# A change to a kernel

A Trainium2 kernel in raw Bass. Each change is traced through the code before it is run; then its result is given, and at the end why.

## The inputs

From the reference program:

~~~python
D_MODEL = 1024
BATCH = 1
SEQ = 512
DEPTH = 2
RMS_EPS = 1e-6
D_FF = -(-8 * D_MODEL // (3 * 256)) * 256
GDN_HEADS = 4
GDN_HEAD_DIM = 128
GDN_WIDTH = GDN_HEADS * GDN_HEAD_DIM
GDN_CONV = 4
GDN_CHUNK = 64
NSA_HEADS = 8
NSA_HEAD_DIM = 64
NSA_GROUPS = 2
NSA_HPG = NSA_HEADS // NSA_GROUPS
NSA_WIDTH = NSA_HEADS * NSA_HEAD_DIM
NSA_KV_WIDTH = NSA_GROUPS * NSA_HEAD_DIM
CMP_LEN = 32
CMP_STRIDE = 16
CMP_HIDDEN = 256
SLC_LEN = 64
N_SELECT = 8
WINDOW = 512
NSA_QBLOCK = SLC_LEN
FORCED_SCORE = 1e6
NEG_INF = -1e30
D_MIX = GDN_WIDTH + NSA_WIDTH
IN_SPLITS = (GDN_WIDTH,) * 4 + (GDN_HEADS,) * 2 + (NSA_WIDTH,) + (NSA_KV_WIDTH,) * 6 + (3 * NSA_HEADS,)
IN_COLS = sum(IN_SPLITS)
NUM_BUCKETS = 32
REL_MAX_DIST = 128
RWKV_HEAD = 64
RWKV_HEADS = D_MODEL // RWKV_HEAD
DECAY_LORA = 64
AAA_LORA = 64
GATE_LORA = 160
RWKV_GN_EPS = 64e-5
kernel_name = 'hybrid_gdn_nsa_rwkv7_trunk'
~~~

The reference program's inputs, by name, type and shape:

~~~text
x: float32 [1, 512, 1024]
rel_bias: float32 [32, 8]
final_norm: float32 [1024]
e_attn_norm: float32 [1, 1024]
e_w_in: float32 [1, 1024, 3360]
e_conv_w: float32 [1, 4, 1536]
e_a_log: float32 [1, 4]
e_dt_bias: float32 [1, 4]
e_gdn_norm: float32 [1, 128]
e_cmpk_pe: float32 [1, 32, 64]
e_cmpk_w1: float32 [1, 2048, 256]
e_cmpk_w2: float32 [1, 256, 64]
e_cmpv_pe: float32 [1, 32, 64]
e_cmpv_w1: float32 [1, 2048, 256]
e_cmpv_w2: float32 [1, 256, 64]
e_w_out: float32 [1, 1024, 1024]
e_ffn_norm: float32 [1, 1024]
e_ffn_gate: float32 [1, 1024, 2816]
e_ffn_up: float32 [1, 1024, 2816]
e_ffn_down: float32 [1, 2816, 1024]
o_attn_norm: float32 [1, 1024]
o_mu: float32 [1, 6, 1024]
o_w_r: float32 [1, 1024, 1024]
o_w_k: float32 [1, 1024, 1024]
o_w_v: float32 [1, 1024, 1024]
o_w_o: float32 [1, 1024, 1024]
o_w0: float32 [1, 1024]
o_w1: float32 [1, 1024, 64]
o_w2: float32 [1, 64, 1024]
o_a0: float32 [1, 1024]
o_a1: float32 [1, 1024, 64]
o_a2: float32 [1, 64, 1024]
o_g1: float32 [1, 1024, 160]
o_g2: float32 [1, 160, 1024]
o_k_k: float32 [1, 1024]
o_k_a: float32 [1, 1024]
o_r_k: float32 [1, 16, 64]
o_lnx_w: float32 [1, 1024]
o_lnx_b: float32 [1, 1024]
o_ffn_norm: float32 [1, 1024]
o_ffn_gate: float32 [1, 1024, 2816]
o_ffn_up: float32 [1, 1024, 2816]
o_ffn_down: float32 [1, 2816, 1024]
~~~

## The kernel

This version passes the check below. Parts that the changes do not touch are left out, as marked.

~~~python
import math
from contextlib import ExitStack
import concourse.bass as bass
from concourse import mybir
F32 = mybir.dt.float32
ALU = mybir.AluOpType
ACT = mybir.ActivationFunctionType
P = 128
SEQ = 512
D_MODEL = 1024
DT = D_MODEL // P
D_FF = 2816
# ... lines 13 to 17 left out
NH, ND = 8, 64
CMP_LEN, CMP_STRIDE = 32, 16
NCMP = SEQ // CMP_STRIDE - CMP_LEN // CMP_STRIDE + 1
RD = 64
EPITCH = SEQ // RD * (RD + 1)
UNIT = DT * P
# ... lines 24 to 26 left out
BIAS_LEN = 640
NEG = -1e30
DECAY = math.exp(-0.5)
# ... lines 30 to 45 left out
class Turns:
    def __init__(self, n):
        self.n, self.pos, self.used = n, 0, [0] * n
    def at(self, j, it=0, per=0):
        s = (self.pos + j) % self.n
        return s, self.used[s] + it * (per // self.n) + j // self.n
    def advance(self, m):
# ... lines 53 to 63 stand in the diff
        "wa_mm": ("o_sum", 4), "lora_mm": ("vtok_mm", 2), "bda": ("decay_row", 4), "bdb": ("decay_low", 4),
        "tok_out": ("decay_up", 4), "g_out": ("ktok_done", 4), "bdq": ("vnew_done", 4), "bdxt": ("turn_copied", 96),
        "bdu": ("exp_done", 96), "bdz": ("hid_done", 4), "y_out": ("blocks_done", 8),
    }
    def seen(name):
        return carried_on[name][1]
    def sig(name):
        name = carried_on.get(name, (name,))[0]
        if name not in sems:
            sems[name] = ctx.enter_context(nc.semaphore(name))
        return sems[name]
    def sb(name, cols):
        return ctx.enter_context(nc.sbuf_tensor(name, [P, cols], F32))
    with ctx:
# ... lines 78 to 86 left out
        norm_t = sb("norm_t", 2 * SEQ)[:, :].rearrange("p (s t) -> p s t", s=2)
        ARENA = 31000
        arena = sb("arena", ARENA)
        bank = [ctx.enter_context(nc.psum_tensor(f"bank{i}", [P, 512], F32)) for i in range(8)]
        def c(name):
            o, w = COLS[name]
            return con[:, o:o + w]
# ... lines 94 to 96 left out
        class Carve:
            def __init__(self, base, t=arena, top=ARENA):
                self.at, self.t, self.top = base, t, top
            def __call__(self, cols, shape=None):
                a = self.t[:, self.at:self.at + cols]
                self.at += cols
                assert self.at <= self.top, self.at
                return a if shape is None else a.rearrange("p (a b) -> p a b", a=shape)
# ... lines 105 to 140 left out
        R = Carve(0)
        g_a = R(DT * SEQ, DT)
# ... lines 143 to 145 left out
        a_a, v_a, r_a, k_a_ = (R(DT * SEQ, DT) for _ in range(4))
        mixb = R(DT * SEQ, DT)
        left = R.at
        L = Carve(left)
        padmask, hid_g1, hid_g2, hid_wa = L(EPITCH), L(SEQ), L(SEQ), L(SEQ)
        D = Carve(0, dring_t, 2 * D_FF)
        mixa = D(DT * SEQ, DT)
        kk_a = mixa
# ... lines 154 to 171 stand in the diff
            return con[:, o:o + 1]
        def width(u):
            qt = u // 3 % 4
            return P * (qt + 1) if u % 3 < 2 else P // CMP_STRIDE * qt + 7
        PB = (0, 1, 6, 7)
        rings = {e: (Turns(4), Turns(2), Turns(4)) for e in ("sp", "pe", "act", "dve")}
        def k8_product(pe, it, per, j, rhs, gate=None):
            ring, _, banks = rings["pe"]
            s, u = ring.at(j, it, per)
            b, w = banks.at(j, it, per)
# ... lines 182 to 184 left out
            for k in range(DT):
                if gate:
                    pe.wait_ge(sig(gate[0]), gate[1] + k + 1)
                mm = nc.tensor.matmul(bank[b][:, :], wring[:, s, k * P:(k + 1) * P], rhs[:, k, :],
                                      start=k == 0, stop=k == DT - 1)
            mm.then_inc(sig(f"unit_done{s}"), 1)
        def k8_result(eng, who, it, per, j):
            ring, _, banks = rings[who]
# ... lines 193 to 200 left out
        def down_product(pe, it, per, j, gate):
            _, ring, banks = rings["pe"]
# ... lines 203 to 206 left out
            for k in range(FT):
                pe.wait_ge(sig("ff_done"), gate + k + 1)
                mm = nc.tensor.matmul(bank[PB[b]][:, :], dring[:, s, k * P:(k + 1) * P], hidden[:, k, :],
                                      start=k == 0, stop=k == FT - 1)
            mm.then_inc(sig(f"down_done{s}"), 1)
# ... lines 212 to 218 left out
        def _(sp):
            sp.dma_start(x[:, :, :], xT).then_inc(sig("x_loaded"), 16)
            sp.dma_start(con[:, :], cpack).then_inc(sig("con_loaded"), 16)
            sp.dma_start(vec[:, :], vpack).then_inc(sig("vec_loaded"), 16)
            sp.dma_start(oh[0:33, :], onehot).then_inc(sig("onehot_loaded"), 16)
            ring, downs, _ = rings["sp"]
# ... lines 225 to 244 left out
            for j in range(4):
                sp.dma_start(wring[:, j, :], wk8[j, :, :]).then_inc(sig(f"w_full{j}"), 16)
            ring.advance(4)
            loaded[0] = 4
            def load_down(m):
# ... lines 250 to 252 left out
                sp.dma_start(dring[:, s, :], wdn[m, :, :]).then_inc(sig(f"d_full{s}"), 16)
# ... lines 254 to 267 left out
            for i in range(2):
                sp.wait_ge(sig("h_done"), 32 + 4 * i + 4)
                sp.dma_start(outT[:, 4 * i:4 * i + 4, :], ht[:, 4 * i:4 * i + 4, :]).then_inc(sig("stored"), 16)
            sp.wait_ge(sig("stored"), 32)
        @block.gpsimd
        def _(pool):
            pool.wait_ge(sig("bias_row"), 2)
            pool.dma_start(scratch, brow[0:NH, :]).then_inc(sig("row_stored"), 16)
# ... lines 276 to 289 left out
            def every_head(a):
                return a.unsqueeze(1).broadcast_to([P, GH, P])
            with pool.Fori(0, NCHUNK) as n:
                pool.wait_ge(sig("chunk_done"), n + 1)
                g_n = g_col[:, bass.ds(4 * n, 4)].unsqueeze(2).broadcast_to([P, GH, P])
                for dst, src in ((gbc, c("ones")), (gtg, c("gt")), (leg, c("le"))):
                    nc.gpsimd.tensor_tensor(dst, every_head(src), g_n, ALU.mult).then_inc(sig("g_spread"), 1)
                for dst, a in ((k_st, 4), (qst, 0), (v_st, 8)):
                    nc.gpsimd.tensor_copy(dst, proj[:, a:a + 4, bass.ds(CHUNK * n, CHUNK)]
                                          ).then_inc(sig("chunk_staged"), 1)
                pool.wait_ge(sig("qk_mm"), n + 1)
                pool.wait_ge(sig("decay_row"), n + 1)
                nc.gpsimd.tensor_tensor(qst, qst, egr, ALU.mult).then_inc(sig("q_decayed"), 1)
# ... lines 303 to 339 stand in the diff
                nc.scalar.activation(ht[:, 0:4, :], x[:, 0:4, :], ACT.Square).then_inc(sig("sq_a"), 1)
                act.wait_ge(sig("sum_done"), r + 1)
                nc.scalar.activation(norm_t[:, 0, :], bank[2][:, :], ACT.Sqrt, bias=eps(0),
                                     scale=1.0 / D_MODEL).then_inc(sig("rms_done"), 1)
            norm(0)
            with act.Fori(0, 3) as it:
                for j in range(4):
                    act.wait_ge(sig("conv_done"), it * 4 + j + 1)
                    nc.scalar.activation(proj[:, bass.ds(it * 4 + j, 1), :].rearrange("p a t -> p (a t)"),
                                         conv[j % 2], ACT.Silu).then_inc(sig("silu_done"), 1)
            skip("act", 12)
            for i in range(12, IN_UNITS):
                b = k8_result(act, "act", 0, 0, 0)
                skip("act", 1)
                fn, scale = (ACT.Silu, 1.0) if i < 16 else (ACT.Copy, ND ** -0.5 if i < 20 else 1.0)
# ... lines 355 to 357 left out
                act.sem_inc(sig(f"bank_free{b}"), 1)
            act.wait_ge(sig("small_done"), 1)
            nc.scalar.activation(tok[:, :, :], bank[2][:, 0:P].rearrange("p (a b) -> p a b", a=4),
                                 ACT.Copy).then_inc(sig("tok_done"), 1)
            for i in range(2):
                src = proj[:, 20 + i, :]
# ... lines 364 to 368 left out
            for i in range(NH):
                act.wait_ge(sig("bias_mm"), i + 1)
                nc.scalar.activation(bias[:, i, :], bank[4 + i % 4][:, :], ACT.Copy).then_inc(sig("bias_done"), 1)
# ... lines 372 to 375 left out
            nc.scalar.activation(pebias, bank[3][:, 0:4], ACT.Copy).then_inc(sig("pebias_done"), 1)
# ... lines 377 to 380 left out
            for i in range(2):
                act.wait_ge(sig("vtok_mm"), i + 1)
                nc.scalar.activation(vtok[:, 4 * i:4 * i + 4, :], bank[6 + i][:, :].rearrange("p (a b) -> p a b", a=4),
                                     ACT.Copy).then_inc(sig("vtok_done"), 1)
# ... lines 385 to 405 left out
            for i in range(4):
                act.wait_ge(sig("otok_turned"), i + 1)
                nc.scalar.activation(ht[:, 4 + i, :], bank[2 + i][:, :], ACT.Copy).then_inc(sig("mix_nsa"), 1)
# ... lines 409 to 411 left out
            nc.scalar.activation(gaux, gaux, ACT.Exp, scale=-1.0).then_inc(sig("g_step"), 1)
# ... lines 413 to 418 left out
            act.wait_ge(sig("g_sum_mm"), 1)
# ... lines 420 to 425 left out
            with act.Fori(0, NCHUNK) as n:
# ... lines 427 to 435 left out
                act.wait_ge(sig("ktok_mm"), n + 1)
# ... lines 437 to 465 left out
            def lora_results(fn, dst, bias=None):
                for m in range(DT):
                    b = k8_result_bank("act")
                    act.wait_ge(sig("lora_mm"), seen("lora_mm") + lora[0] + 1)
                    lora[0] += 1
                    nc.scalar.activation(dst[:, m, :], bank[b][:, :], fn,
                                         **({"bias": bias[:, m:m + 1]} if bias is not None else {})
                                         ).then_inc(sig("lora_out"), 1)
                    act.wait_ge(sig("lora_out"), lora[0])
                    act.sem_inc(sig(f"bank_free{b}"), 1)
            lora = [0]
            for i, (dst, rows) in enumerate(((hid_g1, P), (hid_g2, 32))):
                b = k8_result(act, "act", 0, 0, 0)
                skip("act", 1)
                nc.scalar.activation(dst[0:rows, :], bank[b][0:rows, :], ACT.Sigmoid).then_inc(sig("hid_g"), 1)
                act.wait_ge(sig("hid_g"), i + 1)
                act.sem_inc(sig(f"bank_free{b}"), 1)
            lora_results(ACT.Copy, g_a)
            rings["act"][0].advance(4)
            for i, fn in enumerate((ACT.Tanh, ACT.Copy)):
                b = k8_result_bank("act")
                act.wait_ge(sig("wa_mm"), seen("wa_mm") + i + 1)
# ... lines 488 to 490 left out
                act.sem_inc(sig(f"bank_free{b}"), 1)
                if i == 0:
                    lora_results(ACT.Sigmoid, k_a_, v("w0"))
                    act.wait_ge(sig("pads"), 1)
                    nc.scalar.activation(e_c[:, :, :, 1:], k_a_.rearrange("p m (c t) -> p m c t", t=RD), ACT.Exp,
                                         scale=-DECAY).then_inc(sig("decay_exp"), 1)
            lora_results(ACT.Sigmoid, a_a, v("a0"))
            with act.Fori(0, 2) as it:
                for j in range(4):
                    b = k8_result(act, "act", it, 4, j)
                    act.sem_inc(sig("carrier"), 1)
                    nc.scalar.activation(v_a[:, bass.ds(it * 4 + j, 1), :].rearrange("p a t -> p (a t)"),
                                         bank[b][:, :], ACT.Copy).then_inc(sig("v_out"), 1)
                    act.wait_ge(sig("v_out"), it * 4 + j + 1)
                    act.sem_inc(sig(f"bank_free{b}"), 1)
# ... lines 506 to 509 left out
            nc.scalar.activation(ei_c[:, :, :, 1:], k_a_.rearrange("p m (c t) -> p m c t", t=RD), ACT.Exp,
                                 scale=DECAY).then_inc(sig("decay_exp"), 1)
            act.wait_ge(sig("decay_exp"), 2)
            act.wait_ge(sig("mixed"), 48)
            for m in range(DT):
                b = k8_result(act, "act", 0, 0, 0)
                skip("act", 1)
                nc.scalar.activation(k_a_[:, m, :], bank[b][:, :], ACT.Copy).then_inc(sig("k_out"), 1)
                nc.scalar.activation(ht[:, m, :], bank[b][:, :], ACT.Square, scale=v("k_k")[:, m:m + 1]
                                     ).then_inc(sig("k_out"), 1)
                act.wait_ge(sig("k_out"), 2 * m + 2)
                act.sem_inc(sig(f"bank_free{b}"), 1)
                if m:
                    act.wait_ge(sig("ksum_mm"), seen("ksum_mm") + m)
                    nc.scalar.activation(ht[:, m - 1, :], bank[2 + (m - 1) % 4][:, :], ACT.Sqrt, bias=eps(1)
                                         ).then_inc(sig("k_root"), 1)
# ... lines 526 to 541 stand in the diff
                    for e in range(2):
# ... lines 543 to 561 stand in the diff
                for e in range(2):
                    half(bdU, u_c[RD * e:RD * e + RD, :, :], e, "bdu")
                act.wait_ge(sig("y_mm"), seen("y_mm") + n + 1)
# ... lines 565 to 576 stand in the diff
            for m in range(DT):
                act.wait_ge(sig("dev_mm"), seen("dev_mm") + m + 1)
                nc.scalar.activation(rsd[:, m, :], bank[4 + m % 2][:, :], ACT.Sqrt, bias=eps(2), scale=1.0 / RD
                                     ).then_inc(sig("dev_root"), 1)
# ... lines 581 to 588 left out
        def _(dve):
            nc.vector.sem_inc(sig("scored"), 2)
            nc.vector.sem_inc(sig("pv_read"), 1)
            nc.vector.sem_inc(sig("pair_done"), 1)
            nc.vector.sem_inc(sig("chunk_done"), 1)
            nc.vector.sem_inc(sig("ff_done"), 2)
            dve.wait_ge(sig("x_loaded"), 16)
            dve.wait_ge(sig("con_loaded"), 16)
            def norm(r):
# ... lines 598 to 600 left out
                nc.vector.reciprocal(norm_t[:, 1, :], norm_t[:, 0, :]).then_inc(sig("rrms_done"), 1)
# ... lines 602 to 611 left out
            with dve.Fori(0, 3) as it:
                for j in range(4):
# ... lines 614 to 626 left out
                    dve.sem_inc(sig(f"bank_free{b}"), 1)
# ... lines 628 to 633 left out
            with dve.Fori(0, 4) as j:
                dve.wait_ge(sig("staged"), 3 * j + 3)
                for u in range(24):
# ... lines 637 to 643 left out
                    dve.sem_inc(sig("carrier"), 1)
# ... lines 645 to 663 left out
                for br in range(3):
                    scale = rg.rearrange("p (a b) -> p a b", b=3)[:, :, br:br + 1].broadcast_to([P, 8, ND])
# ... lines 666 to 718 left out
                nc.vector.tensor_tensor(qk, heads(6), dup, ALU.mult).then_inc(sig("qk_done"), 1)
# ... lines 720 to 732 left out
                        nc.vector.tensor_tensor(xi, xi, heads(4), ALU.subtract).then_inc(sig("x_step"), 1)
                    nc.vector.tensor_tensor(xit, xit, heads(5), ALU.subtract).then_inc(sig("x_step"), 1)
# ... lines 735 to 771 left out
            def add_down(total):
                ring, banks = rings["dve"][1:]
                with dve.Fori(0, DT // 4) as it:
                    for j in range(4):
# ... lines 776 to 781 left out
                        dve.sem_inc(sig(f"bank_free{b}"), 1)
# ... lines 783 to 820 left out
            with dve.Fori(0, 2) as it:
                for j in range(4):
# ... lines 823 to 829 left out
                    dve.sem_inc(sig(f"bank_free{b}"), 1)
# ... lines 831 to 847 left out
            for m in range(DT):
                dve.wait_ge(sig("k_root"), m + 1)
                step(nc.vector.reciprocal(ht[:, m, :], ht[:, m, :]))
                nc.vector.tensor_scalar(norm_t[:, m % 2, :], a_a[:, m, :], -1.0, v("k_a")[:, m:m + 1], ALU.add, ALU.mult
                                        ).then_inc(sig("key_mod"), 1)
                step(nc.vector.scalar_tensor_tensor(ht[:, m, :], k_a_[:, m, :], v("k_k")[:, m:m + 1], ht[:, m, :],
                                                    ALU.mult, ALU.mult))
                dve.wait_ge(sig("key_mod"), m + 1)
                step(nc.vector.scalar_tensor_tensor(k_a_[:, m, :], norm_t[:, m % 2, :], 1.0, k_a_[:, m, :],
                                                    ALU.add, ALU.mult))
                step(nc.vector.tensor_tensor(a_a[:, m, :], a_a[:, m, :], ht[:, m, :], ALU.mult))
                step(nc.vector.tensor_tensor(chunked(k_a_, m), chunked(k_a_, m), ei_c[:, m, :, 1:], ALU.mult))
# ... lines 860 to 880 stand in the diff
                                            tiles(0)[RD * e:RD * e + RD, :, :], all_tiles("gt64", e), ALU.mult
# ... lines 882 to 887 stand in the diff
                    for e in range(2):
                        nc.vector.tensor_tensor(bdAK[RD * e:RD * e + RD, 4 * g:4 * g + 4, RD * e:RD * e + RD],
                                                kb[RD * e:RD * e + RD, :, 0:RD], all_tiles("lt64", e, 4), ALU.mult
                                                ).then_inc(sig("ak_out"), 1)
                    nc.vector.tensor_tensor(rk_c[:, 4 * g:4 * g + 4, :], kb[:, :, RD:], all_tiles("le64", None, 4),
# ... lines 893 to 920 stand in the diff
            for m in range(DT):
                dve.wait_ge(sig("mean_mm"), seen("mean_mm") + m + 1)
                nc.vector.scalar_tensor_tensor(mixb[:, m, :], bank[2 + m % 2][:, :], -1.0 / RD, kk_a[:, m, :],
                                               ALU.mult, ALU.add).then_inc(sig("centered"), 1)
            dve.wait_ge(sig("centered"), DT)
            dve.sem_inc(sig("y_read"), 8)
            for m in range(DT):
                dve.wait_ge(sig("bonus_mm"), seen("bonus_mm") + m + 1)
                nc.vector.tensor_tensor(v_a[:, m, :], bank[(0, 1)[m % 2]][:, :], v_a[:, m, :], ALU.mult
                                        ).then_inc(sig("bonus"), 1)
                dve.wait_ge(sig("dev_root"), m + 1)
                step(nc.vector.reciprocal(rsd[:, m, :], rsd[:, m, :]))
                step(nc.vector.tensor_tensor(mixb[:, m, :], mixb[:, m, :], rsd[:, m, :], ALU.mult))
                step(nc.vector.tensor_scalar(mixb[:, m, :], mixb[:, m, :], v("lnw")[:, m:m + 1], v("lnb")[:, m:m + 1],
# ... lines 935 to 940 stand in the diff
            gate_ups(1)
            add_down(4 * DT)
            norm(4)
        @block.tensor
        def _(pe):
            pe.wait_ge(sig("con_loaded"), 16)
            def norm_sum(r):
                for k in range(DT):
                    pe.wait_ge(sig("sq_a" if k < 4 else "sq_d"), r + 1)
                    mm = nc.tensor.matmul(bank[2][:, :], c("ones"), ht[:, k, :], start=k == 0, stop=k == DT - 1)
                mm.then_inc(sig("sum_done"), 1)
# ... lines 952 to 966 left out
            for t in range(4):
                for k in range(DT):
                    mm = nc.tensor.matmul(bank[2][:, 32 * t:32 * t + 32], ht[:, k, P * t:P * t + P], ws[:, k, :],
                                          start=k == 0, stop=k == DT - 1)
            mm.then_inc(sig("small_done"), 1)
# ... lines 972 to 982 left out
            for i in range(8):
                s, u = ring.at(0)
                pe.wait_ge(sig(f"w_full{s}"), 16 * (u + 1))
                for m in range(8):
# ... lines 987 to 991 left out
                    mm = nc.tensor.matmul(bank[3][:, i // 2:i // 2 + 1], w, pv[:, i // 4, tap:tap + 1],
                                          start=tap == 0, stop=tap == 15)
                mm.then_inc(sig(f"unit_done{s}"), 1)
# ... lines 995 to 1002 left out
            for g in range(2):
                for k in range(2):
                    mm = nc.tensor.matmul(bank[5][0:NCMP, 64 * g:64 * g + 64],
                                          hid[:, 2 + k, NCMP * g:NCMP * g + NCMP], cw[:, 1, k, :],
                                          start=k == 0, stop=k == 1)
            mm.then_inc(sig("cmp_mm"), 1)
            pe.wait_ge(sig("proj_done"), IN_UNITS - 12)
            for i in range(2):
                for t in range(4):
                    mm = nc.tensor.transpose(bank[6 + i][:, P * t:P * t + P], proj[:, 23 + 2 * i, P * t:P * t + P],
                                             c("ident"))
                mm.then_inc(sig("vtok_mm"), 1)
            pe.wait_ge(sig("cmp_done"), 2)
            pe.wait_ge(sig("vtok_done"), 2)
            with pe.Fori(0, 4) as j:
# ... lines 1018 to 1025 left out
                def turn(u):
                    pe.wait_ge(sig("exp_done"), j * 24 + u + 1)
                    w = width(u)
                    for b in range(-(-w // P)):
                        n = min(P, w - P * b)
                        mm = nc.tensor.transpose(bank[4][0:n, P * b:P * b + P], probs[u % 2][:, P * b:P * b + n],
                                                 c("ident"))
                    mm.then_inc(sig("turned"), 1)
                def weigh(u):
# ... lines 1035 to 1038 left out
                    for b in range(nb):
# ... lines 1040 to 1042 left out
                        mm = nc.tensor.matmul(bank[5 + br][:, o:o + ND], probsT[u % 2][0:n, P * b:P * b + P], vals,
# ... lines 1044 to 1055 left out
            for i in range(4):
                for t in range(4):
                    mm = nc.tensor.transpose(bank[2 + i][:, P * t:P * t + P], otok[:, t, P * i:P * i + P], c("ident"))
# ... lines 1059 to 1072 left out
            with pe.Fori(0, NCHUNK) as n:
                def four(b, lhs, rhs, s, first=True, last=True):
                    for i in range(GH):
                        mm = nc.tensor.matmul(bank[b][:, P * i:P * i + P], lhs(i), rhs(i), start=first, stop=last)
# ... lines 1077 to 1085 left out
                for i in range(GH):
                    mm = nc.tensor.transpose(bank[7][:, P * i:P * i + P], k_st[:, i, :], c("ident"))
                mm.then_inc(sig("ktok_mm"), 1)
                pe.wait_ge(sig("decay_row"), n + 1)
                for i in range(GH):
                    mm = nc.tensor.transpose(bank[2][:, P * i:P * i + P], v_st[:, i, :], c("ident"))
# ... lines 1092 to 1114 left out
                for i in range(GH):
                    nc.tensor.matmul(bank[2][:, P * i:P * i + P], st[:, i, :], qst[:, i, :], start=True, stop=False)
                    mm = nc.tensor.matmul(bank[2][:, P * i:P * i + P], vn[:, i, :], qk[:, i, :], start=False, stop=True)
# ... lines 1118 to 1144 left out
            ring, _, banks = rings["pe"]
# ... lines 1146 to 1154 left out
            def lora_out(parts):
                for m in range(DT):
                    b = free_bank()
                    for i, (w, rhs) in enumerate(parts):
                        mm = nc.tensor.matmul(bank[b][:, :], w[:, P * m:P * m + P], rhs, start=i == 0,
                                              stop=i == len(parts) - 1)
                    mm.then_inc(bump("lora_mm"), 1)
# ... lines 1162 to 1170 left out
            pe.wait_ge(sig("lora_mm"), seen("lora_mm") + DT)
            pe.sem_inc(sig(f"unit_done{s2}"), 1)
            pe.sem_inc(sig(f"unit_done{s3}"), 1)
            pe.sem_inc(sig("mix_used"), 1)
# ... lines 1175 to 1178 left out
            for i, mx in enumerate((mixb, mixa)):
                b = free_bank()
                for k in range(DT):
                    pe.wait_ge(sig("mixed"), DT * (i + 1) + k + 1)
                    mm = nc.tensor.matmul(bank[b][64 * i:64 * i + 64, :], wring[:, s4, P * k + 64 * i:P * k + 64 * i + 64],
                                          mx[:, k, :], start=k == 0, stop=k == DT - 1)
                mm.then_inc(sig("wa_mm"), 1)
                pe.wait_ge(sig("hid_wa"), i + 1)
                pe.sem_inc(sig("mix_used"), 1)
                lora_out(((wring[64 * i:64 * i + 64, s5, :], hid_wa[64 * i:64 * i + 64, :]),))
            pe.wait_ge(sig("lora_mm"), seen("lora_mm") + 3 * DT)
            pe.sem_inc(sig(f"unit_done{s4}"), 1)
            pe.sem_inc(sig(f"unit_done{s5}"), 1)
            ring.advance(2)
            for i, mx in enumerate((mixb, mixa)):
# ... lines 1194 to 1199 left out
                pe.sem_inc(sig("mix_used"), 1)
# ... lines 1201 to 1208 left out
                                     ).then_inc(sig("ksum_mm"), 1)
            pe.wait_ge(sig("k_out"), 2 * DT)
            pe.wait_ge(sig("k_root"), DT - 4)
            nc.tensor.matmul(bank[2 + (DT - 1) % 4][:, :], c("blk"), ht[:, DT - 1, :], start=True, stop=True
# ... lines 1213 to 1265 stand in the diff
                nc.tensor.matmul(bank[2 + m % 2][:, :], c("blk"), kk_a[:, m, :], start=True, stop=True
                                 ).then_inc(sig("mean_mm"), 1)
            for m in range(DT):
                pe.wait_ge(sig("rk_done"), m + 1)
                if m > 1:
                    pe.wait_ge(sig("bonus"), m - 1)
                nc.tensor.matmul(bank[(0, 1)[m % 2]][:, :], c("blk"), r_a[:, m, :], start=True, stop=True
# ... lines 1273 to 1287 left out
def constants():
# ... lines 1289 to 1314 left out
    onehot = np.zeros((33, BIAS_LEN), np.float32)
    onehot[bucket, np.arange(BIAS_LEN)] = dist >= 0
    onehot[32] = dist < 0
    return a, onehot
def kernel(**inputs):
# ... lines 1320 to 1328 left out
    cpack, onehot = constants()
# ... lines 1330 to 1350 left out
    wk8 = np.concatenate([
# ... lines 1352 to 1358 left out
    wdn = np.concatenate([units(i["e_ffn_down"][0]), units(i["o_ffn_down"][0])], 0)
# ... lines 1360 to 1375 left out
    vpack = np.concatenate([vals[k].reshape(P, -1) for k in VCOLS], 1)
    assert vpack.shape[1] == NVEC
    xT = i["x"][0].T.reshape(DT, P, SEQ).transpose(1, 0, 2)
    nc = bacc.Bacc("TRN2", target_bir_lowering=False, num_devices=1)
    feeds = {"xT": xT, "cpack": cpack, "vpack": vpack, "onehot": onehot, "wk8": wk8, "wdn": wdn}
# ... lines 1381 to 1386 stand in the diff
    return np.ascontiguousarray(r.results[0]["outT"].transpose(2, 1, 0)).reshape(1, SEQ, D_MODEL)
~~~

## The check

Each version is built for the chip and then run in the instruction-level simulator with its race detector on. The run must end, and the outputs must be finite and agree with the reference within bounds. A version can fail by a data race, a semaphore race, a deadlock, NaN or inf, wrong values, a read of memory that it has not written, or a refusal by the build. The simulator fills memory that was never written with NaN and refuses most reads of bytes that still belong to an earlier tile.

## Change 1, to the kernel above

~~~diff
--- before.py
+++ after.py
@@ -53,11 +53,12 @@
         for j in range(m):
             self.used[(self.pos + j) % self.n] += 1
         self.pos = (self.pos + m) % self.n
-def build(nc, xT, cpack, vpack, onehot, wk8, wdn, scratch, outT):
+def build(nc, xT, cpack, vpack, onehot, wk8, wdn, scratch, g_spill, outT):
     ctx = ExitStack()
     sems = {}
     carried_on = {
-        "m_mm": ("kk_mm", 4), "k_mm": ("qk_mm", 4), "rb_mm": ("ktok_mm", 4), "bt_mm": ("vtok2_mm", 4),
+        "z_out": ("qt_done", 28), "xt_sub": ("x_step", 52), "x_sub": ("qk_done", 4), "xtm": ("vtok2_mm", 4),
+        "m_mm": ("kk_mm", 4), "k_mm": ("qk_mm", 4), "rb_mm": ("ktok_mm", 4), "bt_mm": ("g_sum_mm", 1),
         "kt_mm": ("ks_mm", 4), "vt_mm": ("vnew_mm", 4), "g_mm": ("o_mm", 4), "q_mm": ("qt_mm", 28),
         "xmm": ("xx_mm", 28), "u_mm": ("st_mm", 4), "z_mm": ("decay_mm", 12), "y_mm": ("bias_mm", 8),
         "mean_mm": ("otok_turned", 4), "bonus_mm": ("score_mm", 96), "dev_mm": ("turned", 96), "ksum_mm": ("qk_sum", 8),
@@ -154,18 +155,22 @@
         ei_flat = dring_t[:, 0:DT * EPITCH]
         ei_a = ei_flat.rearrange("p (m t) -> p m t", m=DT)
         ei_c = ei_flat.rearrange("p (m c t) -> p m c t", m=DT, c=SEQ // RD)
+        G_ = Carve(0)
+        bdU, bdX, bdQ = (G_(UNIT, DT) for _ in range(3))
+        ry_c = G_(SEQ, DT)
         E_ = Carve(DT * SEQ)
         bdA, bdB, bdK, bdM = (E_(UNIT, DT) for _ in range(4))
         M_ = Carve(left - DT * SEQ)
         bdAK, bdBt, bdKt, bdVt = (M_(UNIT, DT) for _ in range(4))
         H_ = Carve(0, h_t, DT * PITCH)
-        bdQ, bdZ = (H_(UNIT, DT) for _ in range(2))
+        bdV, bdZ = (H_(UNIT, DT) for _ in range(2))
         rb_c, rk_c, vt_c, x_c = (H_(SEQ, DT) for _ in range(4))
         xt_c, q_c, u_c = (D(SEQ, DT) for _ in range(3))
         C_ = Carve(left)
         ar_c = C_(UNIT, DT)
-        z_c, b_c, p_c = C_(SEQ, DT), C_(SEQ, DT), C_(64, DT)
-        g_c, bdU, bdX, bdV, bdXT = b_c, bdB, bdK, bdQ, bdQ
+        z_c, g_c, p_c = C_(SEQ, DT), C_(SEQ, DT), C_(64, DT)
+        b_c = norm_t[:, 0, :].rearrange("p (m t) -> p m t", m=DT)
+        bdXT = bdQ
         rsd = e_flat[:, 0:DT * SEQ].rearrange("p (m t) -> p m t", m=DT)
         def eps(i):
             o = COLS["eps"][0] + i
@@ -303,37 +308,31 @@
                 pool.wait_ge(sig("ktok_done"), n + 1)
                 nc.gpsimd.tensor_tensor(ktok, ktok, eg[:, bass.ds(16 + 4 * n, 4)].unsqueeze(2)
                                         .broadcast_to([P, GH, P]), ALU.mult).then_inc(sig("k_decayed"), 1)
+            pool.wait_ge(sig("lora_out"), DT)
+            pool.dma_start(g_spill, g_a[:, :, :]).then_inc(sig("g_stored"), 16)
+            pool.wait_ge(sig("g_stored"), 16)
             pool.wait_ge(sig("scan_ready"), 1)
-            for a in (bdA, bdB, bdM, bdAK, bdBt, bdKt, bdVt, bdQ, bdZ, bdK):
+            for a in (bdA, bdB, bdK, bdM, bdAK, bdBt, bdKt, bdVt, bdV, bdZ, bdU, bdX, bdQ, z_c):
                 nc.gpsimd.memset(a, 0.0).then_inc(sig("bd_zero"), 1)
-            nc.gpsimd.memset(z_c, 0.0).then_inc(sig("bd_zero"), 1)
-            pool.wait_ge(sig("bd_zero"), 11)
-            with pool.Fori(0, SEQ // RD) as n:
-                pool.wait_ge(sig("scanned"), n + 1)
-                pool.sem_inc(sig("carrier"), 1)
-                for e in range(2):
-                    nc.gpsimd.tensor_copy(bdV[RD * e:RD * e + RD, :, RD * e:RD * e + RD],
-                                          v_a[RD * e:RD * e + RD, :, bass.ds(RD * n, RD)]).then_inc(sig("bdv"), 1)
-                pool.wait_ge(sig("kt_mm"), seen("kt_mm") + n + 1)
-                pool.sem_inc(sig("carrier"), 1)
-                for e in range(2):
-                    nc.gpsimd.tensor_copy(bdX[RD * e:RD * e + RD, :, RD * e:RD * e + RD],
-                                          c("id64")[RD * e:RD * e + RD, :].unsqueeze(1).broadcast_to([RD, DT, RD])
-                                          ).then_inc(sig("bdx"), 1)
+            def chunk(n):
                 for lv in range(5):
                     for g in range(2):
-                        pool.wait_ge(sig("x_sub"), n * 22 + 4 * lv + 2 * g + 1)
+                        pool.wait_ge(sig("x_sub"), seen("x_sub") + n * 10 + 2 * lv + g + 1)
                         pool.sem_inc(sig("carrier"), 1)
                         for e in range(2):
                             nc.gpsimd.tensor_copy(bdX[RD * e:RD * e + RD, 4 * g:4 * g + 4, RD * e:RD * e + RD],
                                                   x_c[RD * e:RD * e + RD, 4 * g:4 * g + 4, :]).then_inc(sig("bdx"), 1)
+            with pool.Fori(0, SEQ // RD - 1) as n:
+                chunk(n)
+            chunk(SEQ // RD - 1)
+            pool.wait_ge(sig("y_out"), seen("y_out") + SEQ // RD)
+            pool.dma_start(g_a[:, :, :], g_spill).then_inc(sig("g_loaded"), 16)
         @block.scalar
         def _(act):
             for b in PB:
                 act.sem_inc(sig(f"bank_free{b}"), 1)
             act.sem_inc(sig("silu_done"), 2)
             act.sem_inc(sig("o_copied"), 1)
-            act.sem_inc(sig("scanned"), 1)
             act.wait_ge(sig("x_loaded"), 16)
             act.wait_ge(sig("con_loaded"), 16)
             def norm(r):
@@ -526,16 +525,14 @@
             act.wait_ge(sig("ksum_mm"), seen("ksum_mm") + DT)
             nc.scalar.activation(ht[:, DT - 1, :], bank[2 + (DT - 1) % 4][:, :], ACT.Sqrt, bias=eps(1)
                                  ).then_inc(sig("k_root"), 1)
-            act.wait_ge(sig("bd_zero"), 11)
-            with act.Fori(0, SEQ // RD) as n:
-                act.wait_ge(sig("scanned"), n + 1)
-                act.sem_inc(sig("carrier"), 1)
-                def half(dst, src, e, s, fn=ACT.Copy):
-                    nc.scalar.activation(dst[RD * e:RD * e + RD, :, RD * e:RD * e + RD], src, fn).then_inc(sig(s), 1)
-                for e in range(2):
-                    half(bdA, kk_a[RD * e:RD * e + RD, :, bass.ds(RD * n, RD)], e, "bda")
-                for e in range(2):
-                    half(bdB, a_a[RD * e:RD * e + RD, :, bass.ds(RD * n, RD)], e, "bdb")
+            act.wait_ge(sig("bd_zero"), 14)
+            def half(dst, src, e, s, fn=ACT.Copy):
+                nc.scalar.activation(dst[RD * e:RD * e + RD, :, RD * e:RD * e + RD], src, fn).then_inc(sig(s), 1)
+            def stage(n, i):
+                e = i % 2
+                src = (kk_a, a_a)[i // 2][RD * e:RD * e + RD, :, bass.ds(RD * n, RD)]
+                half((bdA, bdB)[i // 2], src, e, ("bda", "bdb")[i // 2])
+            def chunk(n, more):
                 for i, (dst, s) in enumerate(((bdBt, "bt_mm"), (bdKt, "kt_mm"), (bdVt, "vt_mm"))):
                     act.wait_ge(sig(s), seen(s) + n + 1)
                     src = bank[4 + i][:, :].rearrange("p (m t) -> p m t", m=DT)
@@ -543,19 +540,22 @@
                         half(dst, src[RD * e:RD * e + RD, :, :], e, "tok_out")
                 nc.scalar.activation(vt_c, bank[6][:, :].rearrange("p (m t) -> p m t", m=DT), ACT.Copy
                                      ).then_inc(sig("tok_out"), 1)
-                act.wait_ge(sig("g_mm"), seen("g_mm") + n + 1)
-                nc.scalar.activation(g_c, bank[1][:, :].rearrange("p (m t) -> p m t", m=DT), ACT.Copy, scale=-1.0
-                                     ).then_inc(sig("g_out"), 1)
-                for lv in range(6):
+                for lv in range(5):
                     for g in range(2):
                         act.wait_ge(sig("q_out"), n * 12 + 2 * lv + g + 1)
-                        if lv == 5:
-                            continue
                         for e in range(2):
                             nc.scalar.activation(bdQ[RD * e:RD * e + RD, 4 * g:4 * g + 4, RD * e:RD * e + RD],
                                                  q_c[RD * e:RD * e + RD, 4 * g:4 * g + 4, :], ACT.Copy
                                                  ).then_inc(sig("bdq"), 1)
-                act.wait_ge(sig("x_sub"), n * 22 + 22)
+                    if more and lv in (1, 2):
+                        stage(n + 1, lv + 1)
+                act.wait_ge(sig("g_mm"), seen("g_mm") + n + 1)
+                nc.scalar.activation(g_c, bank[1][:, :].rearrange("p (m t) -> p m t", m=DT), ACT.Copy, scale=-1.0
+                                     ).then_inc(sig("g_out"), 1)
+                if more:
+                    stage(n + 1, 0)
+                    stage(n + 1, 1)
+                act.wait_ge(sig("xt_sub"), seen("xt_sub") + n * 12 + 12)
                 for e in range(2):
                     half(bdXT, xt_c[RD * e:RD * e + RD, :, :], e, "bdxt")
                 act.wait_ge(sig("u_out"), n + 1)
@@ -565,12 +565,14 @@
                 act.sem_inc(sig("carrier"), 1)
                 nc.scalar.activation(kk_a[:, :, bass.ds(RD * n, RD)], bank[3][:, :].rearrange("p (m t) -> p m t", m=DT),
                                      ACT.Copy).then_inc(sig("y_out"), 1)
-                act.wait_ge(sig("z_out"), 2 * n + 2)
+                act.wait_ge(sig("z_out"), seen("z_out") + 2 * n + 2)
                 for e in range(2):
                     half(bdZ, z_c[RD * e:RD * e + RD, :, :], e, "bdz")
-                act.wait_ge(sig("bdz"), seen("bdz") + 2 * n + 2)
-                act.wait_ge(sig("y_out"), seen("y_out") + n + 1)
-                act.sem_inc(sig("scanned"), 1)
+            for i in range(4):
+                stage(0, i)
+            with act.Fori(0, SEQ // RD - 1) as n:
+                chunk(n, True)
+            chunk(SEQ // RD - 1, False)
             for m in range(DT):
                 act.wait_ge(sig("centered"), m + 1)
                 nc.scalar.activation(ht[:, m, :], mixb[:, m, :], ACT.Square).then_inc(sig("dev_sq"), 1)
@@ -860,21 +862,20 @@
                 step(nc.vector.tensor_tensor(chunked(a_a, m), chunked(a_a, m), ei_c[:, m, :, 1:], ALU.mult))
                 step(nc.vector.tensor_tensor(chunked(kk_a, m), chunked(ht, m), e_c[:, m, :, 0:RD], ALU.mult))
             dve.sem_inc(sig("scan_ready"), 1)
-            dve.wait_ge(sig("bd_zero"), 11)
+            dve.wait_ge(sig("bd_zero"), 14)
             def tiles(b):
                 return bank[b][:, :].rearrange("p (m t) -> p m t", m=DT)
             def all_tiles(name, e=None, n=DT):
                 a = c(name) if e is None else c(name)[RD * e:RD * e + RD, :]
                 return a.unsqueeze(1).broadcast_to([P if e is None else RD, n, RD])
-            with dve.Fori(0, SEQ // RD) as n:
-                dve.wait_ge(sig("scanned"), n + 1)
-                now = bass.ds(RD * n, RD)
-                nc.vector.tensor_copy(b_c, a_a[:, :, now]).then_inc(sig("rhs_staged"), 1)
-                nc.vector.tensor_copy(ar_c[:, :, 0:RD], kk_a[:, :, now]).then_inc(sig("rhs_staged"), 1)
-                nc.vector.tensor_copy(ar_c[:, :, RD:], r_a[:, :, now]).then_inc(sig("rhs_staged"), 1)
-                for e in range(2):
-                    nc.vector.tensor_copy(bdK[RD * e:RD * e + RD, :, RD * e:RD * e + RD],
-                                          k_a_[RD * e:RD * e + RD, :, now]).then_inc(sig("rhs_staged"), 1)
+            def stage(n, i):
+                now, e = bass.ds(RD * n, RD), (i - 3) % 2
+                lo = slice(RD * e, RD * e + RD)
+                dst, src = ((b_c, a_a[:, :, now]), (ar_c[:, :, 0:RD], kk_a[:, :, now]), (ar_c[:, :, RD:], r_a[:, :, now]),
+                            (bdK[lo, :, lo], k_a_[lo, :, now]), (bdK[lo, :, lo], k_a_[lo, :, now]),
+                            (bdV[lo, :, lo], v_a[lo, :, now]), (bdV[lo, :, lo], v_a[lo, :, now]))[i]
+                nc.vector.tensor_copy(dst, src).then_inc(sig("rhs_staged"), 1)
+            def chunk(n, more):
                 dve.wait_ge(sig("m_mm"), seen("m_mm") + n + 1)
                 for e in range(2):
                     nc.vector.tensor_tensor(bdM[RD * e:RD * e + RD, :, RD * e:RD * e + RD],
@@ -882,6 +883,9 @@
                                             ).then_inc(sig("m_out"), 1)
                 for dst in (x_c, xt_c):
                     nc.vector.tensor_copy(dst, all_tiles("id64")).then_inc(sig("m_out"), 1)
+                for e in range(2):
+                    nc.vector.tensor_copy(bdX[RD * e:RD * e + RD, :, RD * e:RD * e + RD], all_tiles("id64", e)
+                                          ).then_inc(sig("m_out"), 1)
                 dve.wait_ge(sig("k_mm"), seen("k_mm") + n + 1)
                 for g in range(2):
                     kb = bank[1 + g][:, :].rearrange("p (m t) -> p m t", m=4)
@@ -893,28 +897,37 @@
                                             ALU.mult).then_inc(sig("ak_out"), 1)
                 dve.wait_ge(sig("rb_mm"), seen("rb_mm") + n + 1)
                 nc.vector.tensor_tensor(rb_c, tiles(3), all_tiles("le64"), ALU.mult).then_inc(sig("rb_out"), 1)
+                nc.vector.tensor_copy(ry_c, ar_c[:, :, RD:]).then_inc(sig("rb_out"), 1)
+                ahead = list(range(7)) if more else []
                 for lv in range(6):
                     for g in range(2):
                         dve.wait_ge(sig("q_mm"), seen("q_mm") + n * 12 + 2 * lv + g + 1)
                         qb = bank[(7, 0)[g]][:, 0:256].rearrange("p (m t) -> p m t", m=4)
                         lm = c("lvl64")[:, RD * lv:RD * lv + RD].unsqueeze(1).broadcast_to([P, 4, RD])
                         nc.vector.tensor_tensor(q_c[:, 4 * g:4 * g + 4, :], qb, lm, ALU.mult).then_inc(sig("q_out"), 1)
+                        if lv > 1 and ahead:
+                            stage(n + 1, ahead.pop(0))
                     for g in range(2):
-                        dve.wait_ge(sig("xmm"), seen("xmm") + n * 12 + 2 * lv + g + 1)
-                        xb = bank[4 + g][:, :].rearrange("p (w m t) -> p w m t", w=2, m=4)
-                        for w, a in enumerate((x_c, xt_c)):
-                            if w == 0 and lv == 5:
+                        for a, s, sub, b, k in ((xt_c, "xtm", "xt_sub", 4, 12), (x_c, "xmm", "x_sub", 2, 10)):
+                            if lv == 5 and a is x_c:
                                 continue
-                            nc.vector.tensor_tensor(a[:, 4 * g:4 * g + 4, :], a[:, 4 * g:4 * g + 4, :], xb[:, w, :, :],
-                                                    ALU.subtract).then_inc(sig("x_sub"), 1)
+                            dve.wait_ge(sig(s), seen(s) + n * k + 2 * lv + g + 1)
+                            nc.vector.tensor_tensor(a[:, 4 * g:4 * g + 4, :], a[:, 4 * g:4 * g + 4, :],
+                                                    bank[b + g][:, 0:256].rearrange("p (m t) -> p m t", m=4),
+                                                    ALU.subtract).then_inc(sig(sub), 1)
                 dve.wait_ge(sig("u_mm"), seen("u_mm") + n + 1)
-                nc.vector.tensor_copy(u_c, tiles(2)).then_inc(sig("u_out"), 1)
+                nc.vector.tensor_copy(u_c, tiles(7)).then_inc(sig("u_out"), 1)
                 dve.wait_ge(sig("z_mm"), seen("z_mm") + n + 1)
                 nc.vector.tensor_tensor(z_c, z_c, tiles(6), ALU.add).then_inc(sig("z_out"), 1)
-                dve.wait_ge(sig("z_out"), 2 * n + 1)
+                dve.wait_ge(sig("z_out"), seen("z_out") + 2 * n + 1)
                 nc.vector.tensor_tensor(z_c, z_c, p_c[:, :, bass.ds(n, 1)].broadcast_to([P, DT, RD]), ALU.mult
                                         ).then_inc(sig("z_out"), 1)
-            dve.wait_ge(sig("scanned"), SEQ // RD + 1)
+            for i in range(7):
+                stage(0, i)
+            with dve.Fori(0, SEQ // RD - 1) as n:
+                chunk(n, True)
+            chunk(SEQ // RD - 1, False)
+            dve.wait_ge(sig("y_out"), seen("y_out") + SEQ // RD)
             for m in range(DT):
                 nc.vector.scalar_tensor_tensor(r_a[:, m, :], r_a[:, m, :], v("r_k")[:, m:m + 1], k_a_[:, m, :],
                                                ALU.mult, ALU.mult).then_inc(sig("rk_done"), 1)
@@ -935,6 +948,7 @@
                                              ALU.mult, ALU.add))
                 dve.wait_ge(sig("bonus"), m + 1)
                 step(nc.vector.tensor_tensor(mixb[:, m, :], mixb[:, m, :], v_a[:, m, :], ALU.add))
+                dve.wait_ge(sig("g_loaded"), 16)
                 nc.vector.tensor_tensor(k_a_[:, m, :], mixb[:, m, :], g_a[:, m, :], ALU.mult).then_inc(sig("gated"), 1)
             add_results(DT, 3 * DT)
             norm(3)
@@ -1213,53 +1227,70 @@
                              ).then_inc(sig("ksum_mm"), 1)
             pe.wait_ge(sig("pc_done"), 1)
             pe.wait_ge(sig("k_root"), DT)
-            with pe.Fori(0, SEQ // RD) as n:
-                def tiles(b, parts, s=None, lo=0, hi=DT, w=RD, at=0):
-                    for m in range(lo, hi):
-                        o = at + (m - lo) * w
-                        for i, (lhs, rhs) in enumerate(parts):
+            def tiles(b, parts, s=None, lo=0, hi=DT, w=RD, start=None, stop=None):
+                for m in range(lo, hi):
+                    o = (m - lo) * w
+                    for i, (lhs, rhs) in enumerate(parts):
+                        if start is None:
                             mm = nc.tensor.matmul(bank[b][:, o:o + w], lhs[:, m, :], rhs(m), start=i == 0,
                                                   stop=i == len(parts) - 1)
-                    if s:
-                        mm.then_inc(sig(s), 1)
-                def stacked(a):
-                    return lambda m: a[:, m, :]
+                        else:
+                            mm = nc.tensor.matmul(bank[b][:, o:o + w], lhs[:, m, :], rhs(m),
+                                                  start=start and m == lo and i == 0, stop=stop,
+                                                  skip_group_check=True)
+                if s:
+                    mm.then_inc(sig(s), 1)
+            def stacked(a):
+                return lambda m: a[:, m, :]
+            def chunk(n):
                 pe.wait_ge(sig("bda"), seen("bda") + 2 * n + 2)
-                pe.wait_ge(sig("rhs_staged"), 5 * n + 5)
+                pe.wait_ge(sig("rhs_staged"), 7 * n + 7)
                 tiles(0, ((bdA, stacked(b_c)),), "m_mm")
                 tiles(1, ((bdK, stacked(ar_c)),), None, 0, 4, P)
                 tiles(2, ((bdK, stacked(ar_c)),), "k_mm", 4, 8, P)
                 pe.wait_ge(sig("bdb"), seen("bdb") + 2 * n + 2)
-                tiles(3, ((bdB, lambda m: ar_c[:, m, RD:]),), "rb_mm")
                 tiles(4, ((bdB, lambda m: c("id64")),), "bt_mm")
                 tiles(5, ((bdK, lambda m: c("id64")),), "kt_mm")
-                pe.wait_ge(sig("bdv"), 2 * n + 2)
+                pe.wait_ge(sig("y_out"), seen("y_out") + n)
+                tiles(3, ((bdB, lambda m: ar_c[:, m, RD:]),), "rb_mm")
+                pe.wait_ge(sig("z_out"), seen("z_out") + 2 * n)
                 tiles(6, ((bdV, lambda m: c("id64")),), "vt_mm")
+                pe.wait_ge(sig("m_out"), 6 * n + 6)
                 pe.wait_ge(sig("ak_out"), 6 * n + 6)
-                pe.wait_ge(sig("tok_out"), seen("tok_out") + 7 * n + 7)
-                tiles(1, ((bdA, stacked(z_c)), (bdAK, stacked(vt_c))), "g_mm")
-                pe.wait_ge(sig("m_out"), 4 * n + 4)
-                pe.wait_ge(sig("rb_out"), n + 1)
+                pe.wait_ge(sig("rb_out"), 2 * n + 2)
+                pe.wait_ge(sig("tok_out"), seen("tok_out") + 7 * n + 4)
                 for lv in range(6):
+                    if lv == 5:
+                        pe.wait_ge(sig("tok_out"), seen("tok_out") + 7 * n + 7)
+                        tiles(1, ((bdA, stacked(z_c)), (bdAK, stacked(vt_c))), "g_mm")
                     for g in range(2):
                         if lv:
-                            pe.wait_ge(sig("x_sub"), n * 22 + 4 * (lv - 1) + 2 * g + 2)
+                            pe.wait_ge(sig("xt_sub"), seen("xt_sub") + n * 12 + 2 * (lv - 1) + g + 1)
                         tiles((7, 0)[g], ((bdM, stacked(xt_c)),), "q_mm", 4 * g, 4 * g + 4)
                     for g in range(2):
                         pe.wait_ge(sig("q_out"), n * 12 + 2 * lv + g + 1)
+                        if lv:
+                            pe.wait_ge(sig("bdx"), n * 20 + 4 * (lv - 1) + 2 * g + 2)
+                        tiles(4 + g, ((bdX, stacked(q_c)),), "xtm", 4 * g, 4 * g + 4)
                         if lv < 5:
                             pe.wait_ge(sig("bdq"), seen("bdq") + n * 20 + 4 * lv + 2 * g + 2)
-                            tiles(4 + g, ((bdQ, stacked(x_c)),), None, 4 * g, 4 * g + 4)
-                        pe.wait_ge(sig("bdx"), n * 22 + (2 if lv == 0 else 4 * lv + 2 * g))
-                        tiles(4 + g, ((bdX, stacked(q_c)),), "xmm", 4 * g, 4 * g + 4, RD, 256)
+                            tiles(2 + g, ((bdQ, stacked(x_c)),), "xmm", 4 * g, 4 * g + 4)
+                pe.wait_ge(sig("x_sub"), seen("x_sub") + n * 10 + 10)
+                pe.wait_ge(sig("bdz"), seen("bdz") + 2 * n)
+                tiles(6, ((bdKt, stacked(vt_c)),), None, start=True, stop=False)
+                tiles(3, ((bdZ, stacked(ry_c)), (bdVt, stacked(rk_c))), None, start=True, stop=False)
                 pe.wait_ge(sig("bdxt"), seen("bdxt") + 2 * n + 2)
                 pe.wait_ge(sig("g_out"), seen("g_out") + n + 1)
-                tiles(2, ((bdXT, stacked(g_c)),), "u_mm")
+                tiles(7, ((bdXT, stacked(g_c)),), "u_mm")
                 pe.wait_ge(sig("u_out"), n + 1)
-                tiles(6, ((bdBt, stacked(u_c)), (bdKt, stacked(vt_c))), "z_mm")
+                tiles(6, ((bdBt, stacked(u_c)),), "z_mm", start=False, stop=True)
                 pe.wait_ge(sig("bdu"), seen("bdu") + 2 * n + 2)
-                tiles(3, ((bdZ, lambda m: ar_c[:, m, RD:]), (bdU, stacked(rb_c)), (bdVt, stacked(rk_c))), "y_mm")
-            pe.wait_ge(sig("scanned"), SEQ // RD + 1)
+                tiles(3, ((bdU, stacked(rb_c)),), "y_mm", start=False, stop=True)
+            pe.wait_ge(sig("bd_zero"), 14)
+            with pe.Fori(0, SEQ // RD - 1) as n:
+                chunk(n)
+            chunk(SEQ // RD - 1)
+            pe.wait_ge(sig("y_out"), seen("y_out") + SEQ // RD)
             for m in range(DT):
                 if m > 1:
                     pe.wait_ge(sig("centered"), m - 1)
@@ -1381,6 +1412,7 @@
     feeds = {k: np.ascontiguousarray(a) for k, a in feeds.items()}
     aps = {k: nc.dram_tensor(k, a.shape, F32, kind="ExternalInput").ap() for k, a in feeds.items()}
     aps["scratch"] = nc.dram_tensor("scratch", (NH, BIAS_LEN), F32, kind="Internal").ap()
+    aps["g_spill"] = nc.dram_tensor("g_spill", (P, DT, SEQ), F32, kind="Internal").ap()
     aps["outT"] = nc.dram_tensor("outT", (P, DT, SEQ), F32, kind="ExternalOutput").ap()
     build(nc, **aps)
     r = run_bass_kernel_spmd(nc, [feeds], core_ids=[0])
~~~

### Trace

1. Hunks in order.
- `build` gains `g_spill`. `carried_on` gains `z_out`, `xt_sub`, `x_sub` and `xtm`; `bt_mm` moves to `("g_sum_mm", 1)`.
- Buffers: `G_ = Carve(0)` lays bdU, bdX, bdQ (1024 columns each) and ry_c (512) over the arena start, where g_a lies. bdV takes bdQ's old place in h_t. g_c takes b_c's old place. b_c becomes `norm_t[:, 0, :]`. bdXT is bdQ.
- Pool: g_a is spilled, 14 memsets run, the bdv copies and the identity bdx copies go, a peeled chunk is added and g is reloaded.
- ACT: staging of bdA and bdB runs ahead, g_out moves late, `scanned` is gone.
- DVE: 7 staging copies, identity into bdX, ry_c, split xtm/xmm, u from bank 7.
- Tail: `g_loaded` wait.
- PE: `tiles` gets start/stop flags, banks are reassigned, and waits on y_out and z_out appear.
- `kernel` gains the g_spill DRAM tensor.

2. Carried bases. With 8 chunks, z_out is carried on `qt_done` (28), xt_sub on `x_step` (52), x_sub on `qk_done` (4), and xtm on `vtok2_mm` (4). The lines that raise those earlier counts are partly left out. `qk_done` is raised once per GDN chunk, and NCHUNK is presumably 512/128 = 4, so base 4 fits. The old `bt_mm` base on vtok2_mm was 4, so the xtm base fits. `g_sum_mm` has `act.wait_ge(sig("g_sum_mm"), 1)`, base 1. `qt_mm` is 28 in the passing code, which matches 7 per chunk for qt_done. `xx_mm` is also 28. For x_step, 52 = 13 per chunk: the shown lines raise it under `xi` and `xit`, with 6 levels of two and one last giving 13. This is plausible. The engine that raises each name matters too: x_step, qk_done and qt_done are raised by DVE in the GDN part (qk_done and x_step are shown under `dve`; qt_done's producer is left out), and vtok2_mm and g_sum_mm by PE. These match the new raisers.

3. Can an old waiter on a carried name be met by new increments? Waits are of the ge kind on monotone counts, and the GDN waiters lie before the scan. The scan follows scan_ready, long after.

4. Space. G_ takes 3*1024+512 = 3584 columns, and g_a has DT*SEQ = 4096. E_ starts at `DT * SEQ` = 4096, so the two do not overlap. C_ = left: ar_c 1024, z_c 512, g_c 512, p_c 64, unchanged in size.

5. Is g_a safe to overwrite? Pool waits lora_out 8. ACT's `lora_results(ACT.Copy, g_a)` is the first user of lora_out, so 8 counts are the g_a writes, each raised on completion. The DMA reads g_a, `g_stored` 16 gates Pool, and the memsets follow. Is lora_out carried? It is not in the printed part of the map, and `act.wait_ge(sig("lora_out"), lora[0])` uses base 0. Every other reader of g_a is DVE's `gated`, after g_loaded. The reload waits y_out 8. At that point bdU, bdX, bdQ and ry_c must be finished with: Y's last matmul reads bdU, and ry_c was read before it on PE. bdXT was read by u_mm, before it. The last y_out implies y_mm completed, and PE completes in order. ACT's writes to bdU and bdQ precede it on ACT, and each was waited by PE. Pool's bdX writes precede on Pool and PE waited bdx. DVE's bdX identity write and ry_c were waited by m_out and rb_out. The Pool DMA is SWDGE on the engine that wrote bdX; the completion of those writes reaches Pool through y_out. The chain holds.

6. Does g_spill's read follow its write? `pool.wait_ge(sig("g_stored"), 16)` orders them.

7. Are the zero fills ordered? Fourteen memsets, and list items count 14: bdA, bdB, bdK, bdM, bdAK, bdBt, bdKt, bdVt, bdV, bdZ, bdU, bdX, bdQ, z_c. ACT, DVE and PE wait 14. Pool has no `bd_zero` wait now, but its first bdX copy waits x_sub base+1. DVE raises that after its own wait for 14, so Pool's memset of bdX is complete and known through DVE. The memsets of bdV and bdZ in h_t, and of bdAK in the mixb area, follow scan_ready as before. scan_ready is a bare `dve.sem_inc` after `step` calls, unchanged. PE's last ksum matmuls read ht, and ht (norm_t) is different from h_t by name. In the old code bdQ and bdZ lay at the same h_t base, so the fill of bdV has the same footprint.

8. b_c in `norm_t[:, 0, :]`. norm_t[:, m % 2] is last written by `key_mod` (DVE) and read by DVE in the second scalar_tensor_tensor after it, through `step`. The last m = 7 uses slot 1; m = 6 used slot 0, and its reader is a `step`, which appears to wait on each instruction. DVE then stages b_c. Order holds on DVE. After the scan, `norm(3)` writes it on ACT, much later. norm_t is 2*SEQ wide, and slice 0 has 512 columns, giving [P, 8, 64].

9. Staging ahead on DVE, middle chunk n. Index 0 writes b_c for n+1. Its reader is m_mm of n, and DVE waited m_mm n+1 at the chunk start. Indices 1 and 2 write ar_c. Its readers are k_mm (waited), rb_mm (waited), and DVE's own ry_c copy. `if lv > 1 and ahead` stages for lv = 2 to 5 with g = 0, 1: eight openings for 7 copies. Is the ry_c read by DVE complete before ar_c's later write? At lv = 2 the loop has waited q_mm, which PE issued after rb_out 2n+2, so the copy is complete. Indices 3 and 4 write bdK, whose readers are k_mm and kt_mm. At lv = 2 the q_mm wait implies PE has passed kt_mm, since matmuls complete in order. Indices 5 and 6 write bdV, read by vt_mm, which is before q_mm. Good.

10. Are the sources of n+1 staging stable? kk_a columns for n+1 are read by ACT stage(n+1, 0/1) and DVE index 1. ACT writes kk_a for n only at y_out. The columns differ, so there is no overlap. In the final chunk nothing is staged.

11. ACT staging of bdB (stage i = 2, 3, at lv 1 and 2) writes bdB for n+1. Readers of bdB are bt_mm and rb_mm of n. At lv 1 ACT has waited q_out n*12+4, DVE raised that after q_mm, and q_mm follows rb_mm on PE. bdA is staged after `g_mm` of n; its readers are m_mm and g_mm. Good. Counts: bda and bdb are each raised 2 per chunk, and PE waits 2n+2.

12. Banks on PE, chunk n+1 start. Bank 0 (m_mm) overwrites the q_mm g = 1 result of lv 5. DVE's q_out for it was waited by PE at lv 5. Banks 1 and 2: bank 1 held g_mm, read by ACT for g_out; PE waited g_out n+1 before u_mm. Bank 2 held xmm g = 0, read by x_sub; PE waited x_sub n*10+10. Bank 4 held xtm, read by xt_sub of lv 5. PE waits bdxt 2n+2, which ACT raises after xt_sub 12n+12. Bank 5 likewise. Bank 3 waits y_out n for chunk n, and bank 6 waits z_out 2n. Bank 7: u_mm's result is read by u_out, waited by PE.

13. Within a chunk. g_mm goes to bank 1 at lv 5, and bank 1's earlier reader ak_out 6n+6 is waited. xmm in banks 2 and 3 at lv 0: bank 2's readers are ak_out, bank 3's rb_out, with 2n+2 waited. xtm in banks 4 and 5 at lv 0: the readers of bt_mm and kt_mm in ACT are tok_out. PE waits 7n+4, and the first four are bdBt and bdKt halves, so both banks are read. q_mm in bank 0 at lv 0: bank 0 is read by bdM's m_out, waited 6n+6 (2 bdM, 2 x copies, 2 bdX). At lv 1 g = 0, q_mm into bank 7 was read for q_out lv 0, which PE waited. xtm at lv 1 into bank 4+g: the old reader xt_sub is waited before q_mm of lv. For xmm into bank 2+g at lv ≥ 1: the reader x_sub of lv-1 is covered by `bdx` n*20+4(lv-1)+2g+2, which Pool raises after x_sub n*10+2(lv-1)+g+1. Good. At lv 5 there is no xmm.

14. x_c and bdX hazards. DVE writes x_c at lv after xmm of the same g. Its other reader is Pool's copy of x_c from lv-1. Is that complete before x_sub lv writes? xmm lv waits bdx for that level, so yes. bdQ: ACT overwrites at lv+1 after q_out, while its reader is xmm at lv. For lv+1 g, q_out is raised after q_mm lv+1 g. PE issued q_mm lv+1 g = 0 after both xmm of lv (g = 0 and 1) in program order, and completion is in order. Good. q_c: DVE writes q_c lv+1 after q_mm lv+1, after the xtm of lv. ACT reads q_c for bdq at lv, and PE's xmm waits bdq, before q_mm lv+1. At lv 5 q_c is read by xtm only. In the next chunk lv 0, q_c g is written after q_mm. Good. Pool writing bdX at lv: readers xtm lv of that half. Pool waits x_sub lv g, which DVE raises after xmm lv g, issued after xtm lv g. Good.

15. bdX identity by DVE at the start of chunk n+1. Readers are xtm at lv 5 of n. DVE waited m_mm n+2, after them in PE order. Pool's last copies of lv 4 were waited by PE at lv 5 (bdx n*20+4*4+2g+2 = 20n+18, 20n+20). Diagonal blocks only are written; the zero fill persists. x_c and xt_c rewrite: Pool's read of x_c is covered by bdx; ACT's read of xt_c is covered by bdxt, waited by PE before m_mm of n+1. Good.

16. bdXT = bdQ: ACT writes bdxt after xt_sub 12n+12. Its old readers, xmm lv 4, precede. At the next chunk lv 0, bdQ is overwritten after q_out, following u_mm. Good.

17. Accumulation with `start=start and m == lo and i == 0`. Bank 6: the m = 0 matmul of bdKt starts, clearing the bank's bits; m = 1 to 7 find clear bits and overwrite; then the bdBt group with start False accumulates. Bank 3: m = 0, i = 0 (bdZ) starts; i = 1 for m = 0 adds; m = 1, i = 0 overwrites, i = 1 adds; then bdU adds. This is the Trainium skill's PSUM idiom of `first_mm` only on the first matmul of the bank, with disjoint columns. All outputs cover 128 partitions. `skip_group_check=True` is given. Bank 6 before: vt_mm read by ACT (tok_out 7n+7, waited at lv 5). Bank 3 before: xmm g = 1 read by x_sub, waited 10n+10. Does anything read bank 6 or 3 between? DVE reads bank 6 after z_mm, ACT reads bank 3 after y_mm.

18. bdZ in the Y product at chunk n: needs bdz 2n, waited. At n = 0 it is the zero fill. ACT writes bdz for n after z_out 2n+2; the reader (Y of n) is earlier on PE than z_mm, hence complete. z_c: read by g_mm at lv 5 of n, with z_c updated in n-1. The `z_out` base+2n wait covers that. DVE writes z_c after z_mm, after g_mm. ACT reads z_c into bdZ of n-1 before DVE writes z_c at n: PE waits bdz 2n before z_mm. Good.

19. Other carried buffers. g_c is written by ACT after g_mm of n; its reader is u_mm of n-1, long before. u_c: DVE writes after u_mm n; readers are z_mm n-1 and ACT's bdu n-1, which PE waited. bdU: ACT writes bdu n after u_out; y_mm n-1 has completed. vt_c, bdKt, bdVt and bdBt: ACT writes at n+1 after bt_mm n+1; readers z and Y of n precede. For bdVt, ACT waits vt_mm. rk_c, bdAK and rb_c: DVE writes after k_mm and rb_mm of n+1. rk_c's reader is the Y part of n, before k_mm of n+1; rb_c's is y_mm of n, before it. ry_c likewise.

20. Could an m_out race arise: bdM is written after m_mm n+1, reader q_mm earlier. Fine. bdBt at `bt_mm`: PE wrote bank 4 and ACT reads it alone; rb_mm goes to bank 3 while ACT may read bank 4. Bank 3 against ACT's kk_a copy of n-1 is ordered by y_out n.

21. Deadlock test. PE at chunk n start waits rhs_staged 7n+7, staged at lv 2 to 5 of n-1, and bda 2n+2, staged by ACT after g_mm of n-1; g_mm precedes. ACT at lv < 5 waits q_out only; g_out comes after lv 4's bdq. g_mm at lv 5 needs tok_out 7n+7, already issued by ACT. In chunk n ACT waits bt_mm n+1, while its chunk n-1 tail waits z_out 2n: DVE supplies it. PE rb_mm waits y_out n: ACT supplies it after y_mm n-1. DVE z_out needs z_mm. No cycle is seen.

22. Same-engine read-after-write on DVE: z_c add then multiply is fenced by a z_out wait. x_c identity then subtract: the intervening q_mm chain waits m_out. q_c is read by others only. xt_sub lv to lv+1: PE waits xt_sub before the next xtm. The last x_sub of n against the next identity write is covered by the 10n+10 wait on PE. The b_c and ar_c first staging reads kk_a and a_a written by `step`. Multi-waited ACT: g_c scale has no in-engine reader. kk_a y_out for n against ACT's staging read for n+1 is in other columns.

23. Tail. DVE waits y_out 8, then reads kk_a and r_a. r_a's last reader is DVE staging. In the scan, k_a_ and v_a are read only by DVE. rsd in e_flat and mixb over M_: mixb is written after mean_mm, after y_out. PE writes banks 2 and 3 after y_out. Banks 4 and 5 go to dev: xt_sub is done. Banks 0 and 1: `bonus_mm`, banks read already. Is the last z_out (DVE reading bank 6) before later PE use of bank 6 ordered? PE no longer has the `scanned` wait that covered z_out. Bank 6 is in PB, whose next use waits a bank_free or a result of rk_done; PE waits `rk_done` m+1, raised by DVE after its final z_out, and the completion is in DVE order. ACT's final bdZ copy writes h_t; later h_t users wait on ACT or DVE events such as dev_root, after it. `hidden` on h_t, if that is its place, is written far later, after norm(3) on chains through ACT.

24. Semaphore count: new names g_stored, g_loaded; z_out, x_sub, xt_sub and xtm are carried; bdv and scanned are gone, so the total does not grow. The `z_out` and `bdx` names used in Fori with 2 * n and n * 20 arithmetic are ordinary. A peeled chunk with a Python int makes `bass.ds(RD*7, RD)`, and `nc.sync`-like register forms are not needed. `stage(n + 1, ...)` in the Fori uses expressions `RD * (n+1)`, legal as `bass.ds(CHUNK * n, ...)` is.

25. Weighing. The riskiest new access is the reuse of g_a's bytes for bdU, bdX, bdQ and ry_c; `pool.wait_ge(sig("g_stored"), 16)` and the y_out wait before the reload close it. What remains open is the bases 28 and 52, whose full producers are left out, and h_t's later users. No fault is found, so a pass is the forecast.

Verdict before the run: it passes the check (chance of passing: 77 in 100).

### Result

The version failed with a data race.

~~~text
RaceCondition: Single-core race (core 0)
WRITE(h) without proper synchronization with prior op WRITE(h) which is Activation instruction #693, but this WRITE is only synchronized with Activation instructions through #692.
Prior Instruction I-1342 : ACT Activation wait:S[qt_done]>=44 out=[dt.float32@h_set+1024:[[4128, 64], [128, 8], [1, 64]]] in=[dt.float32@arena_set+29760:[[31000, 64], [1, 512]], 0, 1, 0] func=ActivationFunctionType.Copy  update:S[hid_done]++1
[cut]
~~~

## Trying a fix

The prior write is ACT #693, waiting `qt_done` >= 44 = 28 + 2*7 + 2: the first `bdZ` half of the last chunk, at h+1024, raising `hid_done`, which carries `bdz`. The later writer is not named; it is likely ACT's own Square into `ht`, taken to lie in `h_t`. That Square waits `centered`; DVE raises it after `y_out`, raised by #692, one instruction earlier. Nothing waits for the two final `bdz` increments. In earlier chunks PE waits them before the next Y. The change removed the wait `seen("bdz") + 2 * n + 2` that stood before `scanned`. A repair can supply `bdz` base + 16 before the Squares. One ACT wait after the peeled chunk does so and covers both halves; waiting inside every chunk is unnecessary.

~~~diff
--- before.py
+++ after.py
@@ -574,4 +574,5 @@
                 chunk(n, True)
             chunk(SEQ // RD - 1, False)
+            act.wait_ge(sig("bdz"), seen("bdz") + 2 * (SEQ // RD))
             for m in range(DT):
                 act.wait_ge(sig("centered"), m + 1)
~~~

The new wait holds ACT until both final `bdZ` halves are complete, so the Squares and everything that follows them are ordered after those writes. Eight chunks raise `bdz` twice each, so base + 16 is reached and no deadlock arises; no buffer or semaphore is added. The risk is another tail access that relied on the removed `scanned` waits, such as bank 6 or a left-out reuse of the arena. The printed ones appear ordered, so a pass is likely. Chance of passing: 85 in 100.

The patched version passed the check.

The run confirms that a wait for both last `bdz` increments before the Squares is enough in the simulator; it was not run on a chip. It does not show which instruction was the later writer: that `ht` lies in `h_t` was guessed from left-out lines. The patch cures the fault that the message reports. Putting those copies under `if more:` is another place, untried, since PE reads no `bdZ` after chunk 7.

## Why change 1 failed

The rule, as the message shows it for this pair: an earlier ACT write does not count as complete for a later ACT write without a wait or an explicit drain. Before the change, ACT's own waits on `bdz` and `y_out` at the end of each chunk gave that order. Chip harm is not settled: the Trainium skill says ScalarE's queue is strict FIFO and shows stale same-engine reads, but that is not a case of write after write.

The trace in hindsight. Step 23 went wrong. It says "ACT's final bdZ copy writes h_t; later h_t users wait on ACT or DVE events such as dev_root, after it". No wait on chunk 7's `bdz` was named. `dev_root` is raised after the `dev_sq` Squares, so it cannot protect those Squares.

Step 7 also erred with "ht (norm_t) is different from h_t by name": a different name does not show different storage, and `norm_t` is a third name. The only waiter left in the printed code is PE's `seen("bdz") + 2 * n`, which at n = 7 reaches 14 of 16 counts. Step 18 held within the loop but did not follow the last trip out of it.

Step 25 left "h_t's later users" open yet forecast a pass.

To carry over. When a per-iteration completion wait is replaced by a wait in the next iteration, count what the last iteration raises and find who waits for it before its buffer, under any view name, is read or written again, even on the same engine.
